# A change to a kernel

A Trainium2 kernel in raw Bass for eight cores. Each change is traced through the code before it is run; then its result is given, and at the end why.

## The inputs

From the reference program:

~~~python
D_MODEL = 2048
BATCH = 1
SEQ = 8192
DEPTH = 1
EPS = 1e-6
MEM_LEN = 256
CHUNK = 128
A_GROUP_DIM = 128
A_GROUPS = D_MODEL // A_GROUP_DIM
A_WIDTH = A_GROUPS * A_GROUP_DIM
QK_NOPE = 128
QK_ROPE = 64
V_DIM = 128
MLA_HEADS = D_MODEL // V_DIM
Q_LORA = 512
KV_LORA = 512
MLA_WIDTH = MLA_HEADS * V_DIM
QK_DIM = QK_NOPE + QK_ROPE
ROPE_THETA = 10000.0
Q_BLOCK = 128
MEM_HEADS = 4
MEM_HEAD_DIM = D_MODEL // MEM_HEADS
MEM_WIDTH = MEM_HEADS * MEM_HEAD_DIM
N_BRANCH = 3
BRANCH_WIDTH = D_MODEL
IN_SIZES = (A_WIDTH, A_WIDTH, A_WIDTH,
            Q_LORA, KV_LORA, QK_ROPE, MLA_WIDTH,
            MEM_WIDTH, MEM_WIDTH)
IN_TOTAL = int(sum(IN_SIZES))
IN_SPLITS = [int(o) for o in np.cumsum(IN_SIZES)[:-1]]
kernel_name = "hybrid_gmlp_mla_memory_gated"
def setup_inputs(seed: int = 0) -> dict:
    key = jax.random.key(seed)
    ks = jax.random.split(key, 24)
    f32 = jnp.float32
    L, D = DEPTH, D_MODEL
    def w(k, shape, fan_in):
        return jax.random.normal(k, shape, f32) * (fan_in ** -0.5)
    def gain(k, shape):
        return 1.0 + 0.02 * jax.random.normal(k, shape, f32)
    def bias(k, shape):
        return 0.01 * jax.random.normal(k, shape, f32)
    return {
        "x": jax.random.normal(ks[0], (BATCH, SEQ, D), f32),
        "mem": jax.random.normal(ks[1], (BATCH, MEM_LEN, D), f32),
        "positions": jnp.broadcast_to(jnp.arange(SEQ, dtype=jnp.int32)[None], (BATCH, SEQ)),
        "g_pre": gain(ks[2], (L, D)),
        "w_in": w(ks[3], (L, D, IN_TOTAL), D),
        "a_ln_g": gain(ks[4], (L, A_WIDTH)),
        "a_ln_b": bias(ks[5], (L, A_WIDTH)),
        "a_w_s": w(ks[6], (L, A_GROUPS, CHUNK, CHUNK), CHUNK),
        "a_b_s": gain(ks[7], (L, A_GROUPS, CHUNK)),
        "q_norm_g": gain(ks[8], (L, Q_LORA)),
        "w_uq": w(ks[9], (L, Q_LORA, MLA_HEADS * QK_DIM), Q_LORA),
        "kv_norm_g": gain(ks[10], (L, KV_LORA)),
        "w_ukv": w(ks[11], (L, KV_LORA, MLA_HEADS * (QK_NOPE + V_DIM)), KV_LORA),
        "mem_norm_g": gain(ks[12], (L, D)),
        "w_mem_kv": w(ks[13], (L, D, 2 * MEM_WIDTH), D),
        "w_gate": w(ks[14], (L, D, N_BRANCH * D), D),
        "b_gate": bias(ks[15], (L, N_BRANCH * D)),
        "w_branch": w(ks[16], (L, N_BRANCH, BRANCH_WIDTH, D), BRANCH_WIDTH),
        "w_out": w(ks[17], (L, D, D), D),
        "g_post": gain(ks[18], (L, D)),
    }
~~~

## The kernel

This version passes the check below. Parts that the changes do not touch are left out, as marked.

~~~python
import numpy as np
import concourse.bass as bass
import concourse.mybir as mybir
from concourse.bass_utils import run_bass_kernel_spmd
F32 = mybir.dt.float32
BF16 = mybir.dt.bfloat16
I32 = mybir.dt.int32
AF = mybir.ActivationFunctionType
ALU = mybir.AluOpType
AX = mybir.AxisListType
P = 128
S = 8192
# ... lines 13 to 21 left out
PC = {}
# ... lines 23 to 26 left out
    PC[_name] = _n
# ... lines 28 to 46 left out
def prep_inputs(inp):
# ... lines 48 to 53 left out
    wu, wv, wza, wcq, wckv, wkr, wzb, wqm, wzm = [w_in[:, o[i]:o[i + 1]] for i in range(9)]
# ... lines 55 to 57 left out
    wcQ = np.ascontiguousarray(wcq.reshape(16, P, 512).transpose(1, 0, 2))
# ... lines 59 to 118 left out
class _Op:
    __slots__ = ("eng", "fn", "reads", "writes", "dma", "key", "ndma", "deps", "needed", "token", "waits", "idx")
class Sched:
# ... lines 122 to 136 left out
    def add(self, eng, fn, reads=(), writes=()):
        op = _Op()
        op.eng, op.fn, op.reads, op.writes = eng, fn, self.pages(reads), self.pages(writes)
        op.dma, op.key, op.ndma = False, None, 0
        op.idx = len(self.ops)
        self.ops.append(op)
        return op
    def dma(self, eng, fn, key, n, reads=(), writes=()):
        op = self.add(eng, fn, reads, writes)
        op.dma, op.key, op.ndma = True, key, n
        return op
    def finalize(self):
# ... lines 149 to 166 left out
        for op in self.ops:
            keep = {}
            for i, kind in op.deps.items():
                src = self.ops[i]
# ... lines 171 to 203 left out
    def emit(self, nc, block, sems, final_waits):
        by_eng = {e: [op for op in self.ops if op.eng == e] for e in self.ENGS}
        def run(e, h):
            for op in by_eng[e]:
                for s, v in op.waits:
                    h.wait_ge(sems[s], v)
                if op.dma:
                    op.fn(h, sems["dma:" + op.key])
# ... lines 212 to 233 left out
def build():
# ... lines 235 to 242 left out
    wcQ_d = dt("wcQ", [P, 16, 512], F32, kind="ExternalInput").ap()
# ... lines 244 to 254 left out
    sb = lambda name, shape, dtype: es.enter_context(nc.sbuf_tensor(name, shape, dtype))
# ... lines 256 to 260 left out
    stat = sb("stat", [P, 256], F32)
    ps = es.enter_context(nc.psum_tensor("ps", [P, 8, 512], F32))
    sc = Sched()
# ... lines 264 to 271 left out
    def pair(b):
        return ps[:, b:b + 2, :].rearrange("p b c -> p (b c)")
    def pregs(b, n=2):
        return tuple("ps%d" % (b + i) for i in range(n))
    def mm32(out_pair_b, w3, act3, h, ks):
        ins = None
        for k in ks:
            for half in range(2):
                ins = h.matmul(ps[:, out_pair_b + half, :], w3[:, k, :], act3(k)[:, half * 512:(half + 1) * 512],
# ... lines 281 to 285 left out
    halfpi = stat[:, 255:256]
    def load_piece(idx, dst_ap, region, key):
        def fn(h, sem, idx=idx, dst_ap=dst_ap):
            h.dma_start(out=dst_ap, in_=wts[idx]).then_inc(sem, 16)
        sc.dma("pool", fn, key, 1, writes=(region,))
    class WStream:
# ... lines 292 to 310 left out
        def prefetch(self, n=None):
            self._issue_upto(self.used + (len(self.bufs) if n is None else n))
    cnt_ = {"eb": 0, "sb": 0, "pt": 0, "ob": 0, "mb": 0, "pp": 0, "sg": 0}
# ... lines 314 to 323 left out
    wcq = v3(98, 16, 512)
    for q in range(4):
        place(("wcA", q), 80 + 4.5 * q, 4.5)
    place("wcQ", 98, 16)
    xa = [v3(114 + 16 * i, 16, 512) for i in range(2)]
    sq = v3(146, 16, 512)
    for q in range(4):
        for i in range(2):
            place(("xa", i, q), 114 + 16 * i + 4 * q, 4)
        place(("sq", q), 146 + 4 * q, 4)
# ... lines 334 to 350 left out
    sc.dma("sp", lambda h, sem: h.dma_start(out=small[:], in_=small_d[:, :]).then_inc(sem, 16), "small", 1, writes=("small",))
    posi = stat[:, 128:192].bitcast(I32)
    sc.dma("sp", lambda h, sem: h.dma_start(out=posi, in_=pos_tm[:, :]).then_inc(sem, 16), "posi", 1, writes=("posi",))
    sc.add("dve", lambda h: h.memset(ones[:], 1.0), writes=("ones",))
    sc.add("dve", lambda h: h.memset(halfpi, float(np.pi / 2)), writes=("halfpi",))
    sc.add("dve", lambda h: h.memset(stat[:, 0:128], 1.0), writes=("st0", "st1"))
    def load_xa(u, parts):
        n, b = ORDER[u], u % 2
        per = 16 // parts
        for q in range(parts):
            def fn(h, sem, q=q):
                h.dma_start(out=v2(114 + 16 * b + 16 // parts * q, 512 * per), in_=xaT[n][:, q * per * 512:(q + 1) * per * 512]).then_inc(sem, 16)
            sc.dma("pool", fn, "xa%d_%d" % (b, q), 1, writes=(("xa", b, q),) if parts == 4 else tuple(("xa", b, r) for r in range(4)))
    ORDER = [1, 3, 0, 2, 5, 4, 7, 6, 9, 8, 11, 10, 13, 12, 15, 14]
    for q in range(4):
        def ld(h, sem, q=q):
            h.dma_start(out=wca[:, 4 * q:4 * q + 4, :], in_=wcA_d[:, 4 * q:4 * q + 4, :]).then_inc(sem, 16)
        sc.dma("pool", ld, "wcA%d" % q, 1, writes=(("wcA", q),))
        def ldx(h, sem, q=q):
            h.dma_start(out=v2(114 + 4 * q, 2048), in_=xaT[ORDER[0]][:, q * 2048:(q + 1) * 2048]).then_inc(sem, 16)
# ... lines 371 to 376 stand in the diff
                                                       scalar2=None, op0=ALU.mult), reads=(reg, "small"), writes=(reg,))
    n_t = 2048
    scr = [v2(16 * k + 8, n_t, F32) for k in range(4)]
    for k in range(4):
        place(("scr", k), 16 * k + 8, 8)
    def table_ops(ang, n, a, kf, m, ii, outs):
        ra, rk, rm, ri = [("scr", k) for k in range(4)]
        ops = []
        add = lambda *x, **y: ops.append(lambda: sc.add(*x, **y))
        ang(add, a, ra)
        add("dve", lambda h: h.tensor_scalar(out=ii, in0=a, scalar1=1.0 / TWO_PI, scalar2=None, op0=ALU.mult), reads=(ra,), writes=(ri,))
        add("dve", lambda h: h.tensor_copy(out=kf, in_=ii), reads=(ri,), writes=(rk,))
        add("dve", lambda h: h.scalar_tensor_tensor(out=a, in0=kf, scalar=-C1, in1=a, op0=ALU.mult, op1=ALU.add), reads=(rk, ra), writes=(ra,))
        add("dve", lambda h: h.scalar_tensor_tensor(out=a, in0=kf, scalar=-C2, in1=a, op0=ALU.mult, op1=ALU.add), reads=(rk, ra), writes=(ra,))
        add("dve", lambda h: h.tensor_scalar(out=m, in0=a, scalar1=float(np.pi), scalar2=-TWO_PI, op0=ALU.is_gt, op1=ALU.mult), reads=(ra,), writes=(rm,))
        add("dve", lambda h: h.tensor_tensor(out=a, in0=a, in1=m, op=ALU.add), reads=(ra, rm), writes=(ra,))
        add("dve", lambda h: h.tensor_scalar(out=m, in0=a, scalar1=float(-np.pi), scalar2=TWO_PI, op0=ALU.is_lt, op1=ALU.mult), reads=(ra,), writes=(rm,))
        add("dve", lambda h: h.tensor_tensor(out=a, in0=a, in1=m, op=ALU.add), reads=(ra, rm), writes=(ra,))
        add("dve", lambda h: h.scalar_tensor_tensor(out=kf, in0=a, scalar=-1.0, in1=a, op0=ALU.mult, op1=ALU.min), reads=(ra,), writes=(rk,))
# ... lines 396 to 403 left out
    posf = stat[:, 192:256 - 1]
    tabs = v2(64, 4096, F32).rearrange("p (n s c) -> p n s c", n=16, s=2)
    KPE = tuple(("kpe2", n) for n in range(16))
    v16 = lambda ap: ap.rearrange("p (n c) -> p n c", n=16)
    def ang_all(add, a, ra):
        for half in range(2):
            add("dve", lambda h, half=half: h.tensor_copy(out=stat[:, 192:224], in_=posi[:, half * 32:half * 32 + 32]), reads=("posi",), writes=("posf",))
            add("dve", lambda h, half=half: h.tensor_tensor(out=a[:, half * 1024:(half + 1) * 1024].rearrange("p (b f) -> p b f", f=32),
                                               in0=stat[:, 192:224].unsqueeze(2).broadcast_to([P, 32, 32]),
                                               in1=small[:, SM_IF:SM_IF + 32].unsqueeze(1).broadcast_to([P, 32, 32]), op=ALU.mult),
                reads=("posf", "small"), writes=(ra,))
    tops = table_ops(ang_all, n_t, scr[0], scr[1], scr[2], scr[3].bitcast(I32),
                     [("cos", tabs[:, :, 0, :], v16, slice(0, P), KPE), ("sin", tabs[:, :, 1, :], v16, slice(0, P), KPE)])
# ... lines 417 to 421 left out
    def ang_own(add, a, ra):
        add("sp_dma", None)
        add("dve", lambda h: h.tensor_scalar(out=a, in0=scr[3][:, 0:1024].bitcast(I32), scalar1=invf, scalar2=None, op0=ALU.mult), reads=(("scr", 3), "small"), writes=(ra,))
    half_t = [s[:, 0:1024] for s in scr]
    idv = lambda ap: ap
    qops = [lambda: sc.dma("sp", lambda h, sem: h.dma_start(out=half_t[3].bitcast(I32), in_=pos_own[0:1, :].to_broadcast([P, 1024])).then_inc(sem, 16),
                           "posq", 1, writes=(("scr", 3),))]
    qops += table_ops(ang_own, 1024, half_t[0], half_t[1], half_t[2], half_t[3].bitcast(I32),
                      [("cos", Tq[0:64, :], idv, slice(0, 64), ("Tq0",)), ("ss", Tq[64:128, :], idv, slice(64, 128), ("Tq1",))])[1:]
    XA = lambda b: tuple(("xa", b, q) for q in range(4))
    scale_cq = [True]
    NQ, NQ_ = 2, 2
    def tile_main(u):
        n, xb_ = ORDER[u], u % 2
        own = n % 2 == 0
        p_ = u % 2
        xt = xa[xb_]
        kr = 4 + p_
        st = 40 * p_
        ssq, mt, vals, fs = stat[:, st:st + 5], stat[:, st + 5:st + 10], stat[:, st + 10:st + 20], stat[:, st + 20:st + 30]
        sr = "st%d" % p_
        jk = ("ckvn", n)
        for b in range(4):
            sc.add("act", lambda h, b=b: h.activation(out=sq[:, 4 * b:4 * b + 4, :], in_=xt[:, 4 * b:4 * b + 4, :], func=AF.Square),
                   reads=(("xa", xb_, b),), writes=(("sq", b),))
            if u >= NQ:
                break
        def lat(b, bank, q, is_q):
            def mm(h):
                ins = None
                for k in range(4 * q, 4 * q + 4):
                    xs = xt[:, k, b * 128:(b + 1) * 128]
                    if is_q:
                        ins = h.matmul(ps[:, bank, :], xs, wcq[:, k, :], start=(k == 0), stop=(k == 15))
                    else:
                        h.matmul(ps[:, bank, :], xs, wca[:, k, 0:512], start=(k == 0), stop=(k == 15))
                        ins = h.matmul(ps[:, kr, b * 64:(b + 1) * 64], xs, wca[:, k, 512:576],
                                       start=(k == 0 and (u >= NQ or b == 0)), stop=(k == 15), skip_group_check=(u < NQ))
                return ins
            sc.add("pe", mm, reads=(("xa", xb_, q), "wcQ" if is_q else ("wcA", q)), writes=pregs(bank, 1) + (() if is_q else pregs(kr, 1)))
        def lat_out(slot, bank):
            sc.add("dve", lambda h: h.tensor_copy(out=craw[:, slot, :], in_=ps[:, bank, :]), reads=pregs(bank, 1), writes=(("craw", slot),))
            sc.add("act", lambda h: h.activation(out=ckvn[:, 0, n * 512:(n + 1) * 512], in_=craw[:, slot, :], func=AF.Square, accum_out=ssq[:, slot:slot + 1]),
                   reads=(("craw", slot),), writes=(jk, sr))
        if u < NQ:
            banks = [rot("mb", 4) for _ in range(4)]
            for q in range(4):
                for b in range(4):
                    lat(b, banks[b], q, 0)
                if u == 1 and q == 2:
                    tile_tail(0)
            for b in range(4):
                lat_out(b, banks[b])
            for op in tops[-2:] if u == 0 else ():
# ... lines 476 to 484 stand in the diff
                    for q in range(4):
                        lat(0 if is_q else b, bank, q, is_q)
                    lat_out(slot, bank)
                if b == 1:
                    tile_tail(u - 1)
        if own:
            j = n // 2
            def mm_bc(h):
                ins = None
                for k in range(16):
                    ins = h.matmul(ps[:, kr, 384:512], ones[:], sq[:, k, 0:128], start=(k == 0), stop=(k == 15))
                return ins
            sc.add("pe", mm_bc, reads=tuple(("sq", q) for q in range(4)) + ("ones",), writes=pregs(kr, 1))
        def mm_ms(h):
            ins = None
            for b in range(4):
                for k in range(16):
                    ins = h.matmul(ps[:, kr, 256 + b:257 + b], sq[:, k, b * 128:(b + 1) * 128], ones[:, 0:1], start=(k == 0), stop=(k == 15))
            return ins
        sc.add("pe", mm_ms, reads=tuple(("sq", q) for q in range(4)) + ("ones",), writes=pregs(kr, 1))
        sc.add("dve", lambda h: h.tensor_scalar(out=vals[:, 5:9], in0=ps[:, kr, 256:260], scalar1=1.0 / D, scalar2=EPS, op0=ALU.mult, op1=ALU.add),
               reads=pregs(kr, 1), writes=(sr,))
        sc.add("dve", lambda h: h.tensor_scalar(out=mt, in0=ssq, scalar1=1.0 / 512, scalar2=None, op0=ALU.mult), reads=(sr,), writes=(sr,))
        sc.add("dve", lambda h: h.scalar_tensor_tensor(out=vals[:, 0:4], in0=vals[:, 5:9], scalar=EPS, in1=mt[:, 0:4], op0=ALU.mult, op1=ALU.add), reads=(sr,), writes=(sr,))
        if own:
            sc.add("dve", lambda h: h.scalar_tensor_tensor(out=vals[:, 4:5], in0=vals[:, 5:6], scalar=EPS, in1=mt[:, 4:5], op0=ALU.mult, op1=ALU.add), reads=(sr,), writes=(sr,))
        sc.add("act", lambda h: h.activation(out=vals[:, 0:9], in_=vals[:, 0:9], func=AF.Sqrt), reads=(sr,), writes=(sr,))
        sc.add("dve", lambda h: h.reciprocal(out=fs[:, 0:9], in_=vals[:, 0:9]), reads=(sr,), writes=(sr,))
        for slot in range(5 if own else 4):
            sc.add("dve", lambda h, slot=slot: h.tensor_scalar(out=cn[:, slot, :], in0=craw[:, slot, :], scalar1=fs[:, slot:slot + 1], scalar2=None, op0=ALU.mult),
# ... lines 515 to 520 left out
        sc.add("dve", lambda h: h.tensor_tensor(out=krs.rearrange("p b d c -> p b (d c)"), in0=ps[:, kr, 0:256].rearrange("p (b c) -> p b c", b=4),
                                              in1=fs[:, 5:9].unsqueeze(2).broadcast_to([P, 4, 64]), op=ALU.mult), reads=pregs(kr, 1) + (sr,), writes=("krs",))
        sc.add("dve", lambda h: h.tensor_tensor(out=kra, in0=krs, in1=ct, op=ALU.mult), reads=("krs", kp), writes=("kra",))
        sc.add("dve", lambda h: h.tensor_tensor(out=krb, in0=krs, in1=sn, op=ALU.mult), reads=("krs", kp), writes=("krb",))
# ... lines 525 to 528 left out
    def tile_tail(u):
# ... lines 530 to 534 left out
        tsl = slice(n * 512, (n + 1) * 512)
        for i in range(2):
# ... lines 537 to 542 left out
            sc.add("pe", tr, reads=tuple(("cn", b) for b in range(4)) + ("ident",), writes=pregs(6 + i, 1))
# ... lines 544 to 549 left out
        for kk_ in range(2):
            sc.add("act", lambda h, kk_=kk_: h.activation(out=ckvn[:, kk_, tsl], in_=tb[0][:, kk_ * 512:(kk_ + 1) * 512], func=AF.Copy,
                                                         scale=small[:, SM_KVG + kk_:SM_KVG + kk_ + 1]), reads=pregs(6, 1) + ("small",), writes=(("ckvn", n),))
            sc.add("dve", lambda h, kk_=kk_: h.tensor_scalar(out=ckvn[:, 2 + kk_, tsl], in0=tb[1][:, kk_ * 512:(kk_ + 1) * 512],
                                                            scalar1=small[:, SM_KVG + 2 + kk_:SM_KVG + 3 + kk_], scalar2=None, op0=ALU.mult),
                   reads=pregs(7, 1) + ("small",), writes=(("ckvn", n),))
        sc.add("act", lambda h: h.activation(out=kpe2[:, tsl], in_=kt_[:, 0:512], func=AF.Copy), reads=pregs(kr, 1), writes=(("kpe2", n),))
        if own:
            j = n // 2
            bank = rot("mb", 4)
# ... lines 560 to 566 left out
            for k in range(4):
                sc.add("dve", lambda h, k=k: h.tensor_scalar(out=cqn[:, k, j * 128:(j + 1) * 128], in0=qb[:, k * 128:(k + 1) * 128],
                                                           scalar1=small[:, SM_QNG + k:SM_QNG + k + 1], scalar2=None, op0=ALU.mult),
# ... lines 570 to 575 left out
    VAUG = tuple(("vaug", t) for t in range(16))
# ... lines 577 to 582 left out
        for hf in range(2):
# ... lines 584 to 624 left out
    def q_units(hd, wh, wr):
        units = []
        for half in range(2):
            hs = slice(half * 512, (half + 1) * 512)
# ... lines 629 to 689 left out
    def emit_qk(s):
# ... lines 691 to 709 left out
        sc.add("pe", fn, reads=tuple(sorted({("kT", ke // 4) for ke in s["kes"]})) + tuple(sorted({("kpe2", ke // 4) for ke in s["kes"]}))
               + tuple(("qn", hd % 2, o) for o in (0, 512)) + tuple(("qr", hd % 2, o) for o in (0, 512)),
# ... lines 712 to 718 left out
    def emit_min(s):
        if s["G"] < s["ja"]:
            return
        k0, m, n, pt = s["kes"][0] % 8, len(s["kes"]), s["n"], s["pt"]
        for r in range(2):
            ev = pT[pt][:, r, 0:m * n].rearrange("p (i c) -> p i c", c=n)[:, :, 0:128]
            mv = maskb.rearrange("p (i r) c -> p r i c", r=2)[:, r, k0 // 2:k0 // 2 + m, :]
            sc.add("dve", lambda h, ev=ev, mv=mv: h.tensor_tensor(out=ev, in0=ev, in1=mv, op=ALU.min), reads=(("pT", pt), "maskb"), writes=(("pT", pt),))
    def emit_pv(s):
# ... lines 728 to 741 left out
        sc.add("pe", fn, reads=(("pT", pt),) + tuple(sorted({("vaug", ke // 4) for ke in s["kes"]})), writes=pregs(ob, 1))
        return ob
    def emit_final(s, ob):
# ... lines 745 to 748 left out
        for j in range(nj):
            sc.add("dve", lambda h, j=j: h.tensor_scalar(out=on[f][:, j, :], in0=ov[:, j, 0:128], scalar1=rcp[f][:, j:j + 1], scalar2=None, op0=ALU.mult),
# ... lines 751 to 758 left out
                return ins
            sc.add("pe", fn, reads=(("on", f), "ident"), writes=pregs(b, 1))
            sc.add("dve", lambda h: h.tensor_copy(out=yb[:, hd, ja * 128:(ja + nj) * 128], in_=tb[:, 0:nj * 128]), reads=pregs(b, 1), writes=(("yb", hd),))
        return tr
    for u in range(16):
        if u == 0:
            tile_main(0)
            sc.dma("pool", lambda h, sem: h.dma_start(out=tri[:], in_=tri_d[:, :]).then_inc(sem, 16), "tri", 1, writes=("tri",))
        else:
# ... lines 768 to 775 stand in the diff
            wsh.prefetch()
        if 1 <= u < 6:
            for op in qops[3 * (u - 1):3 * u]:
                op()
    sc.dma("pool", lambda h, sem: h.dma_start(out=v2(161, 1024), in_=mask_d[:, :]).then_inc(sem, 16), "mask", 1, writes=("maskb",))
    sc.add("dve", lambda h: h.memset(vaug[:, :, 128:129], 1.0), writes=VAUG)
    all_steps = []
    for hd in range(NHEAD):
        all_steps += steps_of(hd)
    per_head = len(all_steps) // NHEAD
    n_c = len([s for s in all_steps[:per_head] if s["pi"] == 2])
    n_ab = per_head - n_c
    first_of_pass = {s["i"] for q, s in enumerate(all_steps[:per_head]) if q == 0 or all_steps[q - 1]["last"]}
# ... lines 789 to 801 left out
    HT_KB = [165 + 2 * k for k in range(8)] + [2 * k for k in range(8)]
    hT = lambda k: v2(HT_KB[k], 1024)
    for k in range(16):
        place(("hT", k), HT_KB[k], 2)
    HT = tuple(("hT", k) for k in range(16))
# ... lines 807 to 810 left out
    def load_stg(k):
        i = 8 + k % 2 if k < 8 else k - 8
        sc.dma("sp", lambda h, sem: h.dma_start(out=stg[i], in_=xoT_d[:, k * 1024:(k + 1) * 1024]).then_inc(sem, 16), "stg%d" % i, 1, writes=(("stg", i),))
    def scale_stg(k):
        i = 8 + k % 2 if k < 8 else k - 8
        sc.add("dve", lambda h: h.scalar_tensor_tensor(out=hT(k), in0=stg[i], scalar=small[:, SM_GPRE + k:SM_GPRE + k + 1],
                                                     in1=rstd_o, op0=ALU.mult, op1=ALU.mult), reads=(("stg", i), "rstd_o", "small"), writes=(("hT", k),))
    NEARLY = 8
    MSC = float(512.0 ** -0.5)
    pl_z = []
    for c in range(16):
        pl_z.append(PC["zb"] + c)
# ... lines 823 to 829 stand in the diff
    memn = v3(189, 16, 256)
    place("memn", 189, 8)
    msq = v3(64, 16, 256)
    place("msq", 64, 8)
    kmT = v3(72, 16, 256)
    place("kmT", 72, 8)
    vm = v3(80, 2, 2048)
    place("vm", 80, 8)
    Ah = [v3(88 + 8 * i, 16, 256) for i in range(2)]
    for i in range(2):
        for q in range(8):
            place(("Ah", i, q), 88 + 8 * i + q, 1)
# ... lines 842 to 854 left out
    def next_pair():
        return 2 * rot("pp", 3)
    def single():
        return 6 + rot("sg", 2)
    def proj(ws, act3, act_regs, parts=(range(16),), b=None, later=None):
        w, wr = ws.next()
        w3 = w.rearrange("p (k c) -> p k c", k=16)
        b = next_pair() if b is None else b
        for ks in parts:
            if later is not None and ks.start > 0:
                later.append(lambda ks=ks: sc.add("pe", lambda h: mm32(b, w3, act3, h, ks), reads=(wr,) + tuple(act_regs[ks.start:ks.stop]), writes=pregs(b)))
                continue
            sc.add("pe", lambda h, ks=ks: mm32(b, w3, act3, h, ks), reads=(wr,) + tuple(act_regs[ks.start:ks.stop]), writes=pregs(b))
        return b
# ... lines 869 to 875 left out
    emit_qk(all_steps[0])
    emit_exp(all_steps[0])
    for g, s in enumerate(all_steps):
# ... lines 879 to 889 left out
        if hd == NHEAD - 1:
            if i == 0:
                wsz.prefetch(2)
            if i == n_ab:
                for k in range(NEARLY, 16):
                    load_stg(k)
                wsz.prefetch(NEARLY - 2)
                sc.dma("pool", lambda h, sem: h.dma_start(out=v2(189, 4096), in_=memT[:, :]).then_inc(sem, 16), "memn", 1, writes=("memn",))
            if i >= n_ab + 5 and i - n_ab - 5 < 16 - NEARLY:
                scale_stg(NEARLY + i - n_ab - 5)
        if hd == 0 and i >= 4 and i < 12:
            sl = slice((i - 4) * 128, (i - 3) * 128)
# ... lines 902 to 907 left out
        if g + 1 < len(all_steps):
            emit_qk(all_steps[g + 1])
            emit_exp(all_steps[g + 1])
        emit_min(s)
        goal = min(len(fill), -(-len(fill) * (i - base + 1) // span_))
        while done < goal:
            fill[done]()
            done += 1
        if i == per_head - 1:
            fill, done = [], 0
# ... lines 918 to 926 stand in the diff
        w, wr = wsz.next()
        w3 = w.rearrange("p (k c) -> p k c", k=16)
        bank = single()
        def mm(h):
            ins = None
            for k in range(16):
                ins = h.matmul(ps[:, bank, 0:256], w3[:, k, :], memn[:, k, :], start=(k == 0), stop=(k == 15))
            return ins
        sc.add("pe", mm, reads=(wr, "memn"), writes=pregs(bank, 1))
# ... lines 936 to 942 stand in the diff
               reads=(("yb", c), ("zt", c % 2)), writes=(("yb", c),))
        if c == 0:
            bank = single()
            def mm_ssm(h, bank=bank):
                ins = None
                for k in range(16):
                    ins = h.matmul(ps[:, bank, 0:256], ones[:], msq[:, k, :], start=(k == 0), stop=(k == 15))
                return ins
# ... lines 951 to 953 left out
            sc.add("act", lambda h, bank=bank: h.activation(out=mtmp, in_=ps[:, bank, 0:256], func=AF.Sqrt, bias=EPS, scale=1.0 / D),
                   reads=pregs(bank, 1), writes=(("Ah", 0, 0),))
            sc.add("dve", lambda h: h.reciprocal(out=mrst, in_=mtmp), reads=(("Ah", 0, 0),), writes=(("Ah", 0, 1),))
            for k in range(16):
                sc.add("dve", lambda h, k=k: h.scalar_tensor_tensor(out=memn[:, k, :], in0=memn[:, k, :], scalar=small[:, SM_MEMG + k:SM_MEMG + k + 1],
                                                                  in1=mrst, op0=ALU.mult, op1=ALU.mult),
                       reads=("memn", ("Ah", 0, 1), "small"), writes=("memn",))
# ... lines 961 to 965 left out
    def gate_m(c):
        b = proj(wsz, hT, HT)
        sc.add("act", lambda h: h.activation(out=ym[:, c, :], in_=pair(b), func=AF.Silu), reads=pregs(b), writes=(("ym", c),))
    def mem_v(c):
        grp, kq = c // 4, c % 4
        w, wr = wsz.next()
        w3 = w.rearrange("p (k c) -> p k c", k=4)
        def mm_vm(h):
            ins = None
            for mb in range(2):
                for kk in range(4):
                    ins = h.matmul(ps[:, 6 + mb, :], memn[:, kq * 4 + kk, mb * 128:(mb + 1) * 128], w3[:, kk, :],
                                   start=(kq == 0 and kk == 0), stop=(kq == 3 and kk == 3))
            return ins
        sc.add("pe", mm_vm, reads=(wr, "memn"), writes=pregs(6, 2))
        if kq == 3:
            for mb in range(2):
                sc.add("dve", lambda h, mb=mb: h.tensor_copy(out=vm[:, mb, grp * 512:(grp + 1) * 512], in_=ps[:, 6 + mb, :]),
# ... lines 984 to 991 stand in the diff
        units = []
        for q in range(8):
            def unit(q=q):
                bank = single()
                def mm(h):
                    ins = None
                    for i2 in range(2):
                        fi = 2 * q + i2
                        for dc in range(4):
                            ins = h.matmul(ps[:, bank, i2 * 256:(i2 + 1) * 256], pcs[dc][0][:, fi * 128:(fi + 1) * 128], kmT[:, hm * 4 + dc, :],
                                           start=(dc == 0), stop=(dc == 3))
# ... lines 1003 to 1009 stand in the diff
                           reads=pregs(bank, 1), writes=(("Ah", hm % 2, q),))
            units.append(unit)
        return units
    pms = [v3(104, 2, 1024), v3(197, 2, 1024)]
    for i in range(2):
        for mb in range(2):
            place(("pm", i, mb), (104, 197)[i] + 2 * mb, 2)
    def mem_scores(hm):
# ... lines 1018 to 1031 stand in the diff
        b = next_pair()
        def mm_rs(h):
            ins = None
            for half in range(2):
                for mb in range(2):
                    ins = h.matmul(ps[:, b + half, :], ones[:], pm_[:, mb, half * 512:(half + 1) * 512], start=(mb == 0), stop=(mb == 1))
            return ins
        sc.add("pe", mm_rs, reads=(("pm", hm % 2, 0), ("pm", hm % 2, 1), "ones"), writes=pregs(b))
        for q in range(4):
            sl = slice(q * 256, q * 256 + 256)
            sc.add("dve", lambda h, sl=sl: h.reciprocal(out=rs[:, sl], in_=pair(b)[:, sl]), reads=pregs(b), writes=("rs",))
            for un in units[2 * q:2 * q + 2]:
                un()
    def mem_values(hm):
# ... lines 1046 to 1052 stand in the diff
                for half in range(2):
                    for mb in range(2):
                        ins = h.matmul(ps[:, b + half, :], vm[:, mb, c * 128:(c + 1) * 128], pm_[:, mb, half * 512:(half + 1) * 512],
                                       start=(mb == 0), stop=(mb == 1))
                return ins
            sc.add("pe", mm_ym, reads=(("pm", hm % 2, 0), ("pm", hm % 2, 1), "vm"), writes=pregs(b))
            sc.add("dve", lambda h, b=b, t_=t_: h.tensor_tensor(out=t_, in0=pair(b), in1=rs, op=ALU.mult), reads=pregs(b) + ("rs",), writes=(("tmpb", dc % 2),))
            sc.add("dve", lambda h, c=c, t_=t_: h.tensor_tensor(out=ym[:, c, :], in0=ym[:, c, :], in1=t_, op=ALU.mult),
                   reads=(("ym", c), ("tmpb", dc % 2)), writes=(("ym", c),))
    for un in absorb_units(0):
        un()
    mem_scores(0)
    for un in absorb_units(1):
        un()
    for hm in range(4):
        mem_sums(hm, absorb_units(hm + 2) if hm < 2 else [])
        if hm >= 2:
            for c in range(4 * hm, 4 * hm + 4):
                gate_m(c)
        if hm < 3:
            mem_scores(hm + 1)
        mem_values(hm)
# ... lines 1075 to 1095 left out
    pl_a = [PC["v"] + i for i in range(16)] + [PC["u"] + c for c in range(16)] + [PC["za"] + c for c in range(16)]
    wsa = WStream("wa", RING, pl_a)
    wsa.prefetch()
    sc.dma("pool", lambda h, sem: h.dma_start(out=v2(149, 2048), in_=wsT_d[:, :]).then_inc(sem, 16), "wsTb", 1, writes=("wsTb",))
    for grp in range(4):
        for kq in range(4):
            w, wr = wsa.next()
            w3 = w.rearrange("p (k c) -> p k c", k=4)
            for j in range(8):
                def mm_vt(h, w3=w3, kq=kq, j=j):
                    ins = None
                    for kk in range(4):
                        ins = h.matmul(ps[:, j, :], hT(kq * 4 + kk)[:, j * 128:(j + 1) * 128], w3[:, kk, :],
                                       start=(kq == 0 and kk == 0), stop=(kq == 3 and kk == 3))
                    return ins
                sc.add("pe", mm_vt, reads=(wr,) + HT, writes=pregs(j, 1))
        for j in range(8):
            sc.add("act", lambda h, j=j, grp=grp: h.activation(out=vg[:, j, grp * 512:(grp + 1) * 512], in_=ps[:, j, :], func=AF.Gelu_apprx_tanh),
                   reads=pregs(j, 1), writes=(("vg", j, grp),))
            sc.add("dve", lambda h, j=j, grp=grp: h.bn_stats(out=bsts[:, j, grp, :], in_=vg[:, j, grp * 512:(grp + 1) * 512]),
                   reads=(("vg", j, grp),), writes=("bst",))
    for g in range(16):
        sc.add("dve", lambda h, g=g: h.tensor_tensor(out=wsTb[:, g, :], in0=wsTb[:, g, :], in1=tri[:], op=ALU.mult),
# ... lines 1119 to 1123 left out
    def ld_row(dst, off, key, region):
        sc.dma("sp", lambda h, sem: h.dma_start(out=dst, in_=rows_d[0:1, off:off + 512].to_broadcast([P, 512])).then_inc(sem, 16), key, 1, writes=(region,))
    def ln_units(g):
# ... lines 1127 to 1131 left out
        for j in range(8):
            def unit(j=j):
# ... lines 1134 to 1136 left out
                sc.add("dve", lambda h: h.scalar_tensor_tensor(out=vs, in0=vs, scalar=mvs[:, j, 0:1], in1=lnt[i], op0=ALU.subtract, op1=ALU.mult),
                       reads=(("vg", j, g), "bst", ("lnt", i)), writes=(("vg", j, g),))
                sc.add("dve", lambda h: h.scalar_tensor_tensor(out=vs, in0=vs, scalar=mvs[:, j, 1:2], in1=lnt[i + 1], op0=ALU.mult, op1=ALU.add),
# ... lines 1140 to 1142 left out
    lnu = [un for g in range(4) for un in ln_units(g)]
    for c in range(16):
        b = proj(wsa, hT, HT)
        sc.add("act", lambda h, b=b, c=c: h.activation(out=ya(c), in_=pair(b), func=AF.Gelu_apprx_tanh), reads=pregs(b), writes=(("ya", c),))
        for un in lnu[2 * c:2 * c + 2]:
            un()
    def sp_units(gq):
        units = []
        def unit(j):
# ... lines 1152 to 1154 left out
            def mm(h):
                ins = None
                for gi in range(4):
                    g = gq * 4 + gi
                    ins = h.matmul(ps[:, bank, gi * 128:(gi + 1) * 128], vg[:, j, g * 128:(g + 1) * 128], wsTb[:, g, :], start=True, stop=True)
                return ins
# ... lines 1161 to 1169 left out
    for c in range(16):
# ... lines 1171 to 1173 left out
        sc.add("dve", lambda h, c=c, z=z: h.tensor_tensor(out=ya(c), in0=ya(c), in1=z, op=ALU.mult),
               reads=(("ya", c), ("zt", c % 2)), writes=(("ya", c),))
        for un in spq[0:2]:
            un()
# ... lines 1178 to 1180 left out
    mg = lambda c: v2(64 + 2 * c, 1024)
    for c in range(16):
        place(("mg", c), 64 + 2 * c, 2)
# ... lines 1184 to 1191 left out
    for c in range(16):
        for n in NORD:
            plist += [PC["gate"] + n * 16 + c, PC["branch"] + n * 16 + c]
    plist += [PC["out"] + i for i in range(6)]
# ... lines 1196 to 1198 left out
    for c in range(16):
        for q, n in enumerate(NORD):
            b = proj(ws4, hT, HT)
            sc.add("act", lambda h, b=b, n=n, c=c: h.activation(out=gt, in_=pair(b), func=AF.Sigmoid,
                                                              bias=small[:, SM_BGATE + n * 16 + c:SM_BGATE + n * 16 + c + 1], scale=1.0),
                   reads=pregs(b) + ("small",), writes=("gt",))
            for un in spq[0:2]:
                un()
            spq = spq[2:]
            if c == 0 and q == 1:
                for un in spq:
                    un()
# ... lines 1211 to 1214 left out
            b2 = next_pair()
            def mm_b(h, b2=b2, w3=w3, yfn=yfn):
                ins = None
                for k in range(16):
                    for half in range(2):
                        ins = h.matmul(ps[:, b2 + half, :], w3[:, k, :], yfn(k)[:, half * 512:(half + 1) * 512], start=(k == 0), stop=(k == 15))
                return ins
            sc.add("pe", mm_b, reads=(wr,) + tuple((yname, k) for k in range(16)), writes=pregs(b2))
            if q == 0:
                sc.add("dve", lambda h, b2=b2: h.tensor_tensor(out=acc, in0=pair(b2), in1=gt, op=ALU.mult), reads=pregs(b2) + ("gt",), writes=("acc",))
            else:
                sc.add("dve", lambda h, b2=b2: h.tensor_tensor(out=tmp4, in0=pair(b2), in1=gt, op=ALU.mult), reads=pregs(b2) + ("gt",), writes=("tmp4",))
                if q == 1:
                    sc.add("dve", lambda h: h.tensor_tensor(out=acc, in0=acc, in1=tmp4, op=ALU.add), reads=("acc", "tmp4"), writes=("acc",))
                else:
                    sc.add("dve", lambda h, c=c: h.tensor_tensor(out=mg(c), in0=acc, in1=tmp4, op=ALU.add), reads=("acc", "tmp4"), writes=(("mg", c),))
    wop = [ws4.next() for _ in range(6)]
    for i, k in ((6, 153), (7, 157)):
        place(("wo", i), k, 4)
        load_piece(PC["out"] + i, v2(k, PIECE), ("wo", i), "wo%d" % i)
        wop.append((v2(k, PIECE), ("wo", i)))
    WO_KB = [0, 4, 8, 12, 165, 169, 173, 177]
    for i in range(8, 16):
        place(("wo", i), WO_KB[i - 8], 4)
        load_piece(PC["out"] + i, v2(WO_KB[i - 8], PIECE), ("wo", i), "wo%d" % i)
        wop.append((v2(WO_KB[i - 8], PIECE), ("wo", i)))
    obuf = v3(32, 8, 1024, F32)
    gpb = v2(113, 2048, F32)
    NY = 4
    XO_KB = (121, 129, 189, 197)
    YO_KB = (137, 96, 104, 145)
    xob = [v2(k, 2048, F32) for k in XO_KB]
    yo = [v2(k, 2048, F32) for k in YO_KB]
    junk = v2(161, 1024)
    for j in range(8):
        for g in range(2):
            place(("obuf", j, g), 32 + 4 * j + 2 * g, 2)
    place("gpb", 113, 8)
    for i in range(NY):
        place(("xob", i), XO_KB[i], 8)
        for hf in range(2):
            place(("yo", i, hf), YO_KB[i] + 4 * hf, 4)
    place("junk", 161, 2)
    sc.dma("sp", lambda h, sem: h.dma_start(out=gpb, in_=rows_d[0:1, ROW_GPOST:ROW_GPOST + 2048].to_broadcast([P, 2048])).then_inc(sem, 16),
           "gpb", 1, writes=("gpb",))
    MG = tuple(("mg", c) for c in range(16))
    def load_xob(j):
        sc.dma("sp", lambda h, sem: h.dma_start(out=xob[j % NY], in_=xo_d[j * 128:(j + 1) * 128, :]).then_inc(sem, 16),
               "xob%d" % (j % NY), 1, writes=(("xob", j % NY),))
    def out_mm(j, grp, bank):
        def mm(h):
            ins = None
            for k in range(16):
                ins = h.matmul(ps[:, bank, :], mg(k)[:, j * 128:(j + 1) * 128], wop[grp * 4 + k // 4][0].rearrange("p (k c) -> p k c", k=4)[:, k % 4, :],
                               start=(k == 0), stop=(k == 15))
            return ins
        sc.add("pe", mm, reads=MG + tuple(wop[grp * 4 + q][1] for q in range(4)), writes=pregs(bank, 1))
# ... lines 1272 to 1294 stand in the diff
               reads=(("o8", j),), writes=(("o8", j),))
# ... lines 1296 to 1307 stand in the diff
            load_xob(j + NY)
    sc.finalize()
    sem_names = ["eng:" + e for e in Sched.ENGS] + ["dma:" + k for k in sc.dma_keys]
    sems = {}
    for i, s in enumerate(sem_names):
        sems[s] = es.enter_context(nc.semaphore("s%d" % i))
    final = [("dma:yout%d%d" % (i, hf), 16 * (8 // NY)) for i in range(NY) for hf in range(2)]
    with nc.Block() as block:
        sc.emit(nc, block, sems, final)
# ... lines 1317 to 1327 left out
~~~

## The check

Each version is built for the chip and then run in the instruction-level simulator with its race detector on. The run must end, and the outputs must be finite and agree with the reference within bounds. A version can fail by a data race, a semaphore race, a deadlock, NaN or inf, wrong values, a read of memory that it has not written, or a refusal by the build. The simulator fills memory that was never written with NaN and refuses most reads of bytes that still belong to an earlier tile.

## Change 1, to the kernel above

~~~diff
--- before.py
+++ after.py
@@ -371,6 +371,7 @@
         sc.dma("pool", ldx, "xa0_%d" % q, 1, writes=(("xa", 0, q),))
     sc.dma("pool", lambda h, sem: h.dma_start(out=ident[:], in_=ident_d[:, :]).then_inc(sem, 16), "ident", 1, writes=("ident",))
     load_xa(1, 4)
+    sc.dma("pool", lambda h, sem: h.dma_start(out=wcq[:, :, :], in_=wcQ_d[:, :, :]).then_inc(sem, 16), "wcQ", 1, writes=("wcQ",))
     def scale_w(ks, w_, reg):
         for k in ks:
             sc.add("dve", lambda h, k=k: h.tensor_scalar(out=w_[:, k, :], in0=w_[:, k, :], scalar1=small[:, SM_GPRE + k:SM_GPRE + k + 1],
@@ -476,9 +477,9 @@
                 op()
         else:
             for b in range(4):
-                for q in ((1,), (2,), (3,), ())[b]:
-                    sc.add("act", lambda h, q=q: h.activation(out=sq[:, 4 * q:4 * q + 4, :], in_=xt[:, 4 * q:4 * q + 4, :], func=AF.Square),
-                           reads=(("xa", xb_, q),), writes=(("sq", q),))
+                if b > 0:
+                    sc.add("act", lambda h, b=b: h.activation(out=sq[:, 4 * b:4 * b + 4, :], in_=xt[:, 4 * b:4 * b + 4, :], func=AF.Square),
+                           reads=(("xa", xb_, b),), writes=(("sq", b),))
                 accs = [(b, 0)] + ([(4, 1)] if own and b == (3 if u == NQ_ else 0) else [])
                 for slot, is_q in accs:
                     bank = rot("mb", 4)
@@ -768,8 +769,6 @@
             tile_main(u)
         if u + 2 < 16:
             load_xa(u + 2, 1)
-        if u == 0:
-            sc.dma("pool", lambda h, sem: h.dma_start(out=wcq[:, :, :], in_=wcQ_d[:, :, :]).then_inc(sem, 16), "wcQ", 1, writes=("wcQ",))
         if u == 1:
             scale_w(range(16), wcq, "wcQ")
         if u == 2:
@@ -823,7 +822,7 @@
         if c >= 4 and c < 12:
             pl_z += [PC["memk"] + 2 * (c - 4), PC["memk"] + 2 * (c - 4) + 1]
     for i in range(8):
-        pl_z += [PC["memv"] + 2 * i, PC["zm"] + i, PC["memv"] + 2 * i + 1]
+        pl_z += [PC["memv"] + 2 * i, PC["memv"] + 2 * i + 1, PC["zm"] + i]
     pl_z += [PC["qm"] + i for i in range(16)] + [PC["zm"] + 8 + i for i in range(8)]
     RING = (181, 185, 16, 20, 24, 28)
     wsz = WStream("wz", RING + (153, 157, 161), pl_z)
@@ -918,9 +917,14 @@
         if g in pend:
             pend.pop(g)()
         for s in ([all_steps[g - 1]] if g else []) + ([s] if g + 1 == len(all_steps) else []):
+            if g + 1 == len(all_steps) and s is all_steps[g]:
+                rest_z = []
+                zb0 = proj(wsz, hT, HT, (range(8), range(8, 12), range(12, 16)), 4, rest_z)
             ob = emit_pv(s)
             if s["last"]:
                 pend[g + 2] = emit_final(s, ob)
+    for un in rest_z:
+        un()
     for g in sorted(pend):
         pend[g]()
     def mem_k(c):
@@ -936,7 +940,7 @@
         sc.add("act", lambda h: h.activation(out=kmT[:, c, :], in_=ps[:, bank, 0:256], func=AF.Copy), reads=pregs(bank, 1), writes=("kmT",))
     sc.add("dve", lambda h: h.tensor_tensor(out=msq, in0=memn, in1=memn, op=ALU.mult), reads=("memn",), writes=("msq",))
     for c in range(16):
-        b = proj(wsz, hT, HT, (range(8), range(8, 12), range(12, 16)) if c == 0 else (range(16),))
+        b = zb0 if c == 0 else proj(wsz, hT, HT)
         z = zt[c % 2]
         sc.add("act", lambda h, b=b, z=z: h.activation(out=z, in_=pair(b), func=AF.Silu), reads=pregs(b), writes=(("zt", c % 2),))
         sc.add("dve", lambda h, c=c, z=z: h.tensor_tensor(out=yb[:, c, :], in0=yb[:, c, :], in1=z, op=ALU.mult),
@@ -984,8 +988,8 @@
                        reads=pregs(6 + mb, 1), writes=("vm",))
     for c in range(8):
         mem_v(2 * c)
+        mem_v(2 * c + 1)
         gate_m(c)
-        mem_v(2 * c + 1)
     wsq = wsz
     def absorb_units(hm):
         pcs = [wsq.next(q) for q in range(4)]
@@ -1003,7 +1007,7 @@
                     return ins
                 sc.add("pe", mm, reads=tuple(p_[1] for p_ in pcs) + ("kmT",), writes=pregs(bank, 1))
                 dst = Ah[hm % 2][:, 2 * q:2 * q + 2, :].rearrange("p a b -> p (a b)")
-                if q % 2:
+                if True:
                     sc.add("act", lambda h: h.activation(out=dst, in_=ps[:, bank, :], func=AF.Copy, scale=MSC), reads=pregs(bank, 1), writes=(("Ah", hm % 2, q),))
                 else:
                     sc.add("dve", lambda h: h.tensor_scalar(out=dst, in0=ps[:, bank, :], scalar1=MSC, scalar2=None, op0=ALU.mult),
@@ -1018,14 +1022,16 @@
         A_, pm_ = Ah[hm % 2], pms[hm % 2]
         for mb in range(2):
             b = next_pair()
-            def mm_sm(h, mb=mb, b=b):
+            def mm_sm(h, ks, mb=mb, b=b):
                 ins = None
-                for k in range(16):
+                for k in ks:
                     for half in range(2):
                         ins = h.matmul(ps[:, b + half, :], A_[:, k, mb * 128:(mb + 1) * 128], hT(k)[:, half * 512:(half + 1) * 512],
                                        start=(k == 0), stop=(k == 15))
                 return ins
-            sc.add("pe", mm_sm, reads=tuple(("Ah", hm % 2, q) for q in range(8)) + HT, writes=pregs(b))
+            for k0 in (0, 12):
+                ks = range(k0, 12 if k0 == 0 else 16)
+                sc.add("pe", lambda h, f=mm_sm, ks=ks: f(h, ks), reads=tuple(("Ah", hm % 2, q) for q in range(ks.start // 2, ks.stop // 2)) + HT, writes=pregs(b))
             sc.add("act", lambda h, mb=mb, b=b: h.activation(out=pm_[:, mb, :], in_=pair(b), func=AF.Exp), reads=pregs(b), writes=(("pm", hm % 2, mb),))
     def mem_sums(hm, units):
         pm_ = pms[hm % 2]
@@ -1046,7 +1052,7 @@
         pm_ = pms[hm % 2]
         for dc in range(4):
             c = hm * 4 + dc
-            b = next_pair()
+            b = next_pair() if dc < 3 else 6
             t_ = tmpb[dc % 2]
             def mm_ym(h, c=c, b=b):
                 ins = None
@@ -1272,23 +1278,34 @@
     oss = stat[:, 0:32]
     for j in range(NY):
         load_xob(j)
-    for grp in range(2):
+    def out_part(j, grp, bank, ks):
+        def mm(h):
+            ins = None
+            for k in ks:
+                ins = h.matmul(ps[:, bank, :], mg(k)[:, j * 128:(j + 1) * 128], wop[grp * 4 + k // 4][0].rearrange("p (k c) -> p k c", k=4)[:, k % 4, :],
+                               start=(k == 0), stop=(k == 15))
+            return ins
+        sc.add("pe", mm, reads=tuple(("mg", k) for k in ks) + tuple({wop[grp * 4 + k // 4][1]: None for k in ks}), writes=pregs(bank, 1))
+    def out_evict(j, grp, bank):
+        cs = slice(grp * 512, (grp + 1) * 512)
+        sc.add("act", lambda h: h.activation(out=junk[:, 0:512], in_=ps[:, bank, :], func=AF.Square, accum_out=oss[:, 4 * j + grp:4 * j + grp + 1]),
+               reads=pregs(bank, 1), writes=("junk", "oss"))
+        dst, reg = (obuf[:, j, cs], ("obuf", j, grp)) if grp < 2 else (yo[j % NY][:, cs], ("yo", j % NY, 1))
+        sc.add("dve", lambda h: h.tensor_tensor(out=dst, in0=ps[:, bank, :], in1=gpb[:, cs], op=ALU.mult), reads=pregs(bank, 1) + ("gpb",), writes=(reg,))
+    for ks in (range(12), range(12, 16)):
         for j in range(8):
-            bank = (grp * 8 + j) % 8
-            out_mm(j, grp, bank)
-            sc.add("dve", lambda h, j=j, grp=grp, bank=bank: h.tensor_copy(out=obuf[:, j, grp * 512:(grp + 1) * 512], in_=ps[:, bank, :]),
-                   reads=pregs(bank, 1), writes=(("obuf", j, grp),))
-            sc.add("act", lambda h, j=j, grp=grp: h.activation(out=junk[:, 0:512], in_=obuf[:, j, grp * 512:(grp + 1) * 512], func=AF.Square,
-                                                             accum_out=oss[:, 4 * j + grp:4 * j + grp + 1]),
-                   reads=(("obuf", j, grp),), writes=("junk", "oss"))
+            out_part(j, 0, j, ks)
+            if ks.start:
+                out_evict(j, 0, j)
+    for j in range(8):
+        out_mm(j, 1, j)
+        out_evict(j, 1, j)
     for j in range(8):
         b = 2 * (j % 4)
         pj = j % NY
         for half in range(2):
             out_mm(j, 2 + half, b + half)
-            sc.add("act", lambda h, j=j, half=half, b=b: h.activation(out=junk[:, 0:512], in_=ps[:, b + half, :], func=AF.Square,
-                                                                    accum_out=oss[:, 4 * j + 2 + half:4 * j + 3 + half]),
-                   reads=pregs(b + half, 1), writes=("junk", "oss"))
+            out_evict(j, 2 + half, b + half)
         c8, c10 = 64 + j, 80 + j
         sc.add("dve", lambda h, j=j, c8=c8: h.reduce_sum(out=stat[:, c8:c8 + 1], in_=oss[:, 4 * j:4 * j + 4], axis=AX.X), reads=("oss",), writes=(("o8", j),))
         sc.add("act", lambda h, c8=c8: h.activation(out=stat[:, c8:c8 + 1], in_=stat[:, c8:c8 + 1], func=AF.Sqrt, bias=EPS, scale=1.0 / D),
@@ -1296,12 +1313,10 @@
         sc.add("dve", lambda h, c8=c8, c10=c10: h.reciprocal(out=stat[:, c10:c10 + 1], in_=stat[:, c8:c8 + 1]), reads=(("o8", j),), writes=(("o10", j),))
         for hf in range(2):
             hs = slice(hf * 1024, hf * 1024 + 1024)
-            src = obuf[:, j, :] if hf == 0 else pair(b)
-            sc.add("dve", lambda h, src=src, hs=hs, pj=pj, c10=c10: h.scalar_tensor_tensor(out=yo[pj][:, hs], in0=src, scalar=stat[:, c10:c10 + 1], in1=gpb[:, hs],
-                                                                                   op0=ALU.mult, op1=ALU.mult),
-                   reads=(("obuf", j, 0), ("obuf", j, 1), ("o10", j), "gpb") + (pregs(b) if hf else ()), writes=(("yo", pj, hf),))
-            sc.add("dve", lambda h, hs=hs, pj=pj: h.tensor_tensor(out=yo[pj][:, hs], in0=yo[pj][:, hs], in1=xob[pj][:, hs], op=ALU.add),
-                   reads=(("yo", pj, hf), ("xob", pj)), writes=(("yo", pj, hf),))
+            src = obuf[:, j, :] if hf == 0 else yo[pj][:, hs]
+            sc.add("dve", lambda h, src=src, hs=hs, pj=pj, c10=c10: h.scalar_tensor_tensor(out=yo[pj][:, hs], in0=src, scalar=stat[:, c10:c10 + 1], in1=xob[pj][:, hs],
+                                                                                   op0=ALU.mult, op1=ALU.add),
+                   reads=(("obuf", j, 0), ("obuf", j, 1), ("o10", j), ("xob", pj), ("yo", pj, hf)), writes=(("yo", pj, hf),))
             sc.dma("sp", lambda h, sem, j=j, pj=pj, hs=hs: h.dma_start(out=y_d[j * 128:(j + 1) * 128, hs], in_=yo[pj][:, hs]).then_inc(sem, 16),
                    "yout%d%d" % (pj, hf), 1, reads=(("yo", pj, hf),))
         if j + NY < 8:
~~~

### Trace

1. The diff, in order.
 - The `wcQ` load moves ahead of the loop over `u` (98 to 114 KiB, key `wcQ`).
 - The `sq` loop over parts is rewritten.
 - `pl_z` and the `mem_v`/`gate_m` loop change order together (banks 6, 7).
 - The first z projection moves ahead of the last `emit_pv`, on banks 4 and 5, with two parts deferred in `rest_z`; `zb0` replaces the projection at `c == 0`.
 - `absorb_units` evicts only on ACT.
 - `mem_scores` splits k at 12.
 - `mem_values` uses pair 6 for `dc == 3`.
 - The output phase splits grp 0 in k, evicts with `gpb` applied, keeps grp 2 and 3 in `yo`, and fuses the last multiply with the residual add.

2. `wcQ`. The load writes `("wcQ",)` and is now earlier. The first shown use is `scale_w(range(16), wcq, "wcQ")` at u = 1, then `lat(..., is_q)` at u = 2 (`ORDER[2]` = 0, own). `wcA` ends at 98, and `xa` begins at 114, so no printed neighbour overlaps. There is still one load on its key. Closed.

3. `sq` parts. For u >= 2 the first loop emits part 0 and breaks. The old code emitted parts 1, 2, 3 at b = 0, 1, 2; the new code emits them at b = 1, 2, 3. `mm_ms` and `mm_bc` come after the whole loop and read all four `("sq", q)`. Closed by full coverage.

4. Stream order. For i = 0 the list is memv 0, memv 1, zm 0; the calls are `mem_v(0)`, `mem_v(1)`, `gate_m(0)`. For i = 7 it is memv 14, memv 15, zm 7, and the calls match. The accumulation in banks 6 and 7 opens at `kq == 0` and closes at `kq == 3`. `gate_m` between c = 0 and c = 1 takes `next_pair()`, which is 0, 2 or 4, so it never starts a group in 6 or 7. Closed.

5. `zb0`, stream and arguments. The signature is `proj(ws, act3, act_regs, parts, b, later)`, so 4 is the bank and `rest_z` the list. `range(8)` is emitted at once, the other two are appended. Each deferred lambda binds `ks=ks`; `b`, `w3` and `wr` are locals of that one call. The first entry of `pl_z` is zb 0, and no earlier printed `wsz.next()` exists, so the piece is right. For g = last, `s is all_steps[g]` holds only in the second trip of the inner loop, so `rest_z` is made exactly once and drained after the loop.

6. Is `hT` ready? `scale_stg(NEARLY + i - n_ab - 5)` runs in earlier iterations, and each part reads `act_regs[ks.start:ks.stop]`, so parts 8 to 12 and 12 to 16 wait for their own scales. Closed as far as the printed reads show.

7. Could the early `next()` load over data that the last `emit_pv` still reads? Before it, `wsz.prefetch(2)` and `wsz.prefetch(NEARLY - 2)` fill six slots: 181, 185, 16, 20, 24, 28. `next()` may issue the rest, 153, 157, 161. The last mask read at 161 is `emit_min(s)`, added before the inner loop, so page tracking makes that load wait. The placements of `pT` and `vaug` are left out, as is the body of `next`; 153 and 157 remain open.

8. Banks 4 and 5. The deferred parts need them intact until the Silu at c = 0. `emit_pv` writes `pregs(ob, 1)` and the closures in `pend` write `pregs(b, 1)`; their choices are left out. No printed line puts either on 4 or 5. With the projection no longer rotating at c = 0, c = 1, 2, 3 get pairs 0, 2, 4, and `zb0` is read by c = 0's Silu before c = 3 writes. The later reuse is ordered through `pregs`.

9. `absorb_units`: ACT reads a PSUM bank and writes SBUF with `func=AF.Copy, scale=MSC`, the form that odd q already used, legal. `unit(q=q)` gives each closure its own `dst` and `bank`. Closed.

10. `mem_scores`. Part 0..12 reads Ah q 0 to 5, and part 12..16 reads q 6 and 7; Ah q holds k = 2q and 2q+1, so k = 11 is in q 5 and k = 12 in q 6. Start fires only at k = 0 and stop at k = 15. `f=mm_sm, ks=ks` bind per trip. Nothing is emitted between the parts. Closed.

11. `mem_values`, pair 6. For `dc == 3`, `mm_ym` writes banks 6 and 7 and the multiply reads `pair(6)`. `single()` users of these banks declare `pregs(bank, 1)`, so both directions are tracked. The V groups ended earlier. Closed.

12. Output, grp 0. The first pass emits k = 0..11 for j = 0..7 on banks 0..7; the second emits k = 12..15 and evicts. Each bank has one group open, so no `first_mm` clears another group's bits. Reads are `mg` 0..11 with `wop[0..2]`, then `mg` 12..15 with `wop[3]`; tuple over the dict yields its keys. grp 1 on bank j waits for both evictions of bank j through `writes=pregs(bank, 1)`. Closed.

13. Destinations. grp 0 and 1 go to `obuf[:, j, cs]`, with columns 0:512 and 512:1024 of a 4 KiB row. grp 2 and 3 go to `yo[j % 4][:, 1024:1536]` and `[1536:2048]`, the second 4 KiB, which is region `("yo", pj, 1)`. At j = 4 that region is reused, and the `yout01` DMA of j = 0 declared it as read, so the write waits. Final counts stay at 16 * 2 per `yout` key.

14. Arithmetic. The sum of squares is taken from raw PSUM, before `gpb`. Then `y = (o * gpb) * r + x`, equal to the old `(o * r) * gpb + x`. For hf = 1 it reads and writes `yo` at equal addresses and reads `xob`; `load_xob(j + NY)` follows and waits through `("xob", pj)`. The multiply has one PSUM input and one SBUF input, legal for VectorE.

15. One new overlap stands out. `out_evict` adds an ACT Square reading `ps[:, bank, :]` and a DVE multiply reading the same bank. The old code had DVE copy first and ACT read `obuf`; for grp 2 and 3 the DVE read waited on `o10`, which came after ACT. Does anything order these two now? They share only reads: writes are `junk`/`oss` against `obuf` or `yo`. The Trainium skill (PSUM — Partial Sum Buffer) states that a ScalarE read and a VectorE read of one bank and quadrant together raise PSUM_COLLISION. Ordinary read-after-write edges would not separate them. `finalize` records a `kind` per dependency, and its edge-building lines are left out, so whether same-bank readers on two engines are serialised is not visible. This stays the sharpest open risk.

16. Weighing. Every printed index, stream order, accumulation group and region check closes. Open are the two-engine PSUM reads in `out_evict` (a bank conflict if the scheduler adds no reader edge), then the early ring loads and banks 4 and 5, where corruption would need an unseen placement. No printed line establishes a failure. The riskiest new access is the paired read of `ps[:, bank, :]`; its bank reuse is closed by `reads=pregs(bank, 1)`, its mutual order only by omitted lines. The forecast leans to a pass, with a bank conflict as the main alternative.

Verdict before the run: it passes the check (chance of passing: 64 in 100).

### Result

The version failed with a data race.

~~~text
PsumBankConflict: PSUM bank conflict (core 0): DVE READ(ps) and the earlier Activation READ(ps) both use PSUM bank 0, partitions 0-31, and nothing orders them: the earlier instruction is Activation instruction #1064 and engine DVE is only synchronized with Activation instructions through #1063.
Prior Instruction I-30680 : ACT Activation out=[dt.bfloat16@AR_set+82432:[[104960, 128], [1, 512]], dt.float32@stat_set:[[256, 128], [1, 1]]] in=[dt.float32@ps_set:[[4096, 128], [1, 512]], 0, 1, 0] func=ActivationFunctionType.Square  update:S[s1]++1
Current Instruction I-35262 : DVE TensorTensor out=[dt.float32@AR_set+8192:[[52480, 128], [1, 512]]] in=[dt.float32@ps_set:[[4096, 128], [1, 512]], dt.float32@AR_set+28928:[[52480, 128], [1, 512]]] op=AluOpType.mult  update:S[s2]++1
Prior Instruction Traceback:
  File
~~~

## Trying a fix

Step 15 found this fault. Activation #1064 is `out_evict`'s Square, storing `junk` at 161 KiB; the DVE TensorTensor storing `obuf` at 32 KiB shares PSUM bank 0 but waits only through #1063. Declaring the bank written by DVE supplies the missing edge.

~~~diff
--- before.py
+++ after.py
@@ -1292,5 +1292,5 @@
                reads=pregs(bank, 1), writes=("junk", "oss"))
         dst, reg = (obuf[:, j, cs], ("obuf", j, grp)) if grp < 2 else (yo[j % NY][:, cs], ("yo", j % NY, 1))
-        sc.add("dve", lambda h: h.tensor_tensor(out=dst, in0=ps[:, bank, :], in1=gpb[:, cs], op=ALU.mult), reads=pregs(bank, 1) + ("gpb",), writes=(reg,))
+        sc.add("dve", lambda h: h.tensor_tensor(out=dst, in0=ps[:, bank, :], in1=gpb[:, cs], op=ALU.mult), reads=pregs(bank, 1) + ("gpb",), writes=(reg,) + pregs(bank, 1))
     for ks in (range(12), range(12, 16)):
         for j in range(8):
~~~

The declared write makes each DVE multiply wait for the Square on its bank, and the next matmul there waits for the multiply. All `out_evict` calls share the line, so every group is covered. The edge follows program order, so it closes no cycle, and data and space stay the same. The remaining risk is a left-out rule in `finalize`, or a later fault in the `yo` path that this stop hid. Chance of passing: 90 in 100.

The patched version passed the check.

The passing run confirms that a declared write of the bank on the DVE multiply closes the reported conflict; the patched version was not run on a chip. The patch cures the fault: it builds a real wait and keeps every part of the change. It gives up only the overlap of the two reads of one bank, which the rule forbids anyway. The printed lines show no other place to mend.

## Why change 1 failed

The deciding rule is in the message and on the PSUM page of the Trainium skill: two engines may not read one bank × quadrant together, and a shared wait on the matmul orders neither reader behind the other.

Before the change, data chains protected these lines. For groups 0 and 1 ACT read the copy in `obuf`, not the bank. For groups 2 and 3 the DVE read of the bank came behind ACT through `oss`, `("o8", j)` and `("o10", j)`.

By that page a chip would be harmed when the reads overlap: PSUM_COLLISION, status 1004 and wrong data. Both start from the same matmul, so overlap is likely (not run).

The trace in hindsight. Step 15 found the exact pair and the rule, and said that "Ordinary read-after-write edges would not separate them", but left the matter "not visible". Step 16 then forecast a pass, although it named this conflict as the main alternative. The printed kernel pointed the other way: in groups 0 and 1 only DVE read the bank, and in groups 2 and 3 it kept the two engines' reads of a bank apart by a data chain. The change dropped those chains, and no declared write replaced them. The patched version supplies one.

Step 12 closed group 0 on bank reuse against the next matmul, which does not order the two readers. Step 8's claim that c = 1, 2, 3 get pairs 0, 2, 4 fits the printed start `"pp": 0` in `cnt_`, but it also assumes the body of `rot` and that no left-out line calls `next_pair()` earlier. The trace named no second fault, and the run of the patched version showed none.

To carry over. When a change makes two engines access the same bank and quadrant of PSUM, two reads included, find the declared write, data chain or other wait that orders the two accesses. A shared wait on the matmul does not order two readers.
